# A change to a kernel

A Trainium2 kernel in raw Bass. Each change is traced through the code before it is run; then its result is given, and at the end why.

## The inputs

From the reference program:

~~~python
D_MODEL = 1024
BATCH = 1
SEQ = 512
DEPTH = 2
GLA_HEADS = 4
GLA_DK = D_MODEL // 2 // GLA_HEADS
GLA_DV = D_MODEL // GLA_HEADS
GLA_GATE_RANK = 16
GLA_TAU = 16.0
GLA_CHUNK = 64
SWA_HEADS = 16
SWA_KV_HEADS = 2
SWA_HD = 64
WINDOW = 128
SWA_BLOCK = 128
N_BUCKETS = 32
MAX_DISTANCE = 128
PEER_HEADS = 8
PEER_NKEYS = 128
PEER_NEXPERTS = PEER_NKEYS * PEER_NKEYS
PEER_QDIM = 256
PEER_TOPK = 16
PEER_TOKEN_BLOCK = 128
EPS = 1e-6
GLA_QK_W = GLA_HEADS * GLA_DK
GLA_V_W = GLA_HEADS * GLA_DV
SWA_Q_W = SWA_HEADS * SWA_HD
SWA_KV_W = SWA_KV_HEADS * SWA_HD
SPLIT_SIZES = (GLA_QK_W, GLA_QK_W, GLA_V_W, GLA_GATE_RANK, GLA_V_W, SWA_Q_W, SWA_KV_W, SWA_KV_W, D_MODEL, D_MODEL)
IN_W = GLA_QK_W * 2 + GLA_V_W * 2 + GLA_GATE_RANK + SWA_Q_W + SWA_KV_W * 2 + D_MODEL * 2
kernel_name = 'hybrid_gla_swa_peer_block'
_drawn_inputs = setup_inputs
def setup_inputs(seed: int = 0) -> dict:
    key = jax.random.key(seed)
    ks = jax.random.split(key, 21)
    f32 = jnp.float32
    nrm = lambda k, shape, s: jax.random.normal(k, shape, f32) * s
    L, D = DEPTH, D_MODEL
    return {
        'x': nrm(ks[0], (BATCH, SEQ, D), 1.0),
        'c': nrm(ks[1], (BATCH, D), 1.0),
        'w_ada': nrm(ks[2], (L, D, 6 * D), 0.5 * D ** -0.5),
        'b_ada': nrm(ks[3], (L, 6 * D), 0.02),
        'norm1_g': 1.0 + nrm(ks[4], (L, D), 0.02),
        'w_in': nrm(ks[5], (L, D, IN_W), D ** -0.5),
        'gla_gate_w2': nrm(ks[6], (L, GLA_GATE_RANK, GLA_QK_W), GLA_GATE_RANK ** -0.5),
        'gla_gate_b': nrm(ks[7], (L, GLA_QK_W), 0.1),
        'gla_norm_g': 1.0 + nrm(ks[8], (L, GLA_DV), 0.02),
        'swa_qnorm_g': 1.0 + nrm(ks[9], (L, SWA_HD), 0.02),
        'swa_knorm_g': 1.0 + nrm(ks[10], (L, SWA_HD), 0.02),
        'swa_sinks': nrm(ks[11], (L, SWA_HEADS), 0.5),
        'rel_bias': nrm(ks[12], (N_BUCKETS, SWA_HEADS), 0.2),
        'w_up_a': nrm(ks[13], (L, GLA_V_W, D), GLA_V_W ** -0.5),
        'w_up_b': nrm(ks[14], (L, SWA_Q_W, D), SWA_Q_W ** -0.5),
        'w_out': nrm(ks[15], (L, D, D), D ** -0.5),
        'norm2_g': 1.0 + nrm(ks[16], (L, D), 0.02),
        'peer_wq': nrm(ks[17], (L, D, PEER_HEADS * PEER_QDIM), D ** -0.5),
        'peer_subkeys': nrm(ks[18], (L, 2, PEER_NKEYS, PEER_QDIM // 2), (PEER_QDIM // 2) ** -0.5),
        'peer_u': nrm(ks[19], (L, PEER_NEXPERTS, D), D ** -0.5),
        'peer_v': nrm(ks[20], (L, PEER_NEXPERTS, D), 1.0),
    }
def setup_inputs(seed=0):
    import zlib
    import numpy as np
    out = dict(_drawn_inputs(seed))
    spreads = {}
    factors = {'gla_norm_g': 3.495, 'swa_qnorm_g': 7.51, 'swa_knorm_g': 6.515, 'swa_sinks': 53.692}
    for name, (base, spread) in spreads.items():
        noise = np.random.default_rng([zlib.crc32(name.encode()), seed]).standard_normal(out[name].shape)
        drawn = base * np.exp(spread * noise) if base else spread * noise
        out[name] = __import__('jax').numpy.asarray(drawn.astype(out[name].dtype))
    for name, factor in factors.items():
        out[name] = (out[name] * factor).astype(out[name].dtype)
    return out
~~~

## The kernel

This version passes the check below. Parts that the changes do not touch are left out, as marked.

~~~python
from contextlib import ExitStack
import numpy as np
import concourse.bass as bass
from concourse import mybir
ALU = mybir.AluOpType
ACT = mybir.ActivationFunctionType
F32 = mybir.dt.float32
F32R = mybir.dt.float32r
U32 = mybir.dt.uint32
AX_X = mybir.AxisListType.X
P = 128
DEPTH, SEQ, D = 2, 512, 1024
TT = SEQ // P
KC = D // P
# ... lines 15 to 20 left out
PH, NK, TOPK = 8, 128, 16
PICKS = PH * TOPK
DT = TT - 1
DSEQ = DT * P
VB = 6
RING = 8
SPLITS = 4
ROW0 = 9
FIRST_PAIRS = 6
EARLY_BANDS = 10
BAND_BANKS = (0, 1, 4, 5, 6, 7)
ROOTS = (8, 9, 0, 1, 2, 3, 4, 5, 6, 7)
ROOT_BANKS = (4, 5, 6, 7, 2, 3, 6, 7, 2, 3)
LOW0 = 28
# ... lines 35 to 40 stand in the diff
U_VE = U_U + NK
N_SPLIT = U_VE + NK
N_ADA1 = 2 * KC
N_ADA2 = N_ADA - N_ADA1
RAW = 4
FILL = [None if _i % 4 == 0 else U_MIXA + 3 + _i - _i // 4 for _i in range(SH)]
PER_ITEM = 12 * 3 * KC // SH
SWAPPED = {U_OUT - 3: U_OUT - 2, U_OUT - 2: U_OUT - 3}
def held(m):
    return SWAPPED[m] if m in SWAPPED else m
def streamed_at(m):
    return N_ADA2 * (m - 2) // (U_SQ - 2), N_ADA2 * (m - 1) // (U_SQ - 2)
ORDER_OF = []
for _l in range(DEPTH):
# ... lines 55 to 63 left out
    ORDER_OF.append(_o + [("w", m) for m in range(U_WQ + 2, N_SPLIT)])
START = [sum(len(o) for o in ORDER_OF[:_l]) for _l in range(DEPTH + 1)]
PLACE = [{u: START[_l] + p for p, u in enumerate(ORDER_OF[_l])} for _l in range(DEPTH)]
SLOT = [{u: p - NK * _l for u, p in PLACE[_l].items()} for _l in range(DEPTH)]
COPIES_M = 32
def copies_by(l, p):
    first, last = PLACE[l]["w", U_SQ] - START[l], PLACE[l]["w", U_MIXB] - START[l]
    return COPIES_M * min(max(p - first + 1, 0), last - first) // (last - first)
COLUMN_UNITS = ([(m, "act") for m in range(U_Q, U_V)] + [(m, "act") for m in range(U_SQ, U_MIXA)]
                + [(m, "act" if held(m) % 2 == 0 else "dve") for m in range(U_MIXA, U_OUT)]
                + [(m, "dve") for m in range(U_WQ, U_U)] + [(m, "act") for m in range(U_U, U_VE)])
ORDER = {m: n for n, (m, _) in enumerate(COLUMN_UNITS)}
DONE = {}
for _m, _e in COLUMN_UNITS:
    DONE[_m] = (_e, sum(1 for k, e in COLUMN_UNITS if e == _e and k <= _m))
ACT_DONE = sum(1 for _, e in COLUMN_UNITS if e == "act")
DVE_DONE = sum(1 for _, e in COLUMN_UNITS if e == "dve")
C_IDENT, C_IOTA, C_SCAN, C_CAUSAL, C_HEADS, C_ONES, N_CONST = 0, 128, 256, 768, 896, 1024, 1152
# ... lines 82 to 111 left out
def clears_by(l, p):
    first, last = PLACE[l]["w", U_SQ] - START[l], PLACE[l]["w", U_U - 8] - START[l]
    return CLEARS * min(max(p - first + 1, 0), last - first) // (last - first)
# ... lines 115 to 131 left out
def trunk(nc, stream, x_in, c_in, cols_in, rows_in, w2_in, sub_in, rel_in, onehot_in, mask_in, const_in,
          out):
    band_d = nc.dram_tensor("band_bias", (SH, P * 384), F32, kind="Internal").ap()
    act_d = nc.dram_tensor("expert_act", (NK * P * SEQ, 1), F32, kind="Internal").ap()
    act_units = act_d.rearrange("(i j t) o -> i j (t o)", i=NK, j=P)
# ... lines 137 to 141 left out
    def at(name, kb, shape, dt=F32):
        return nc.alloc_sbuf_tensor_at(name, shape, dt, offset=base + int(kb * 1024))
    x = at("x", 0, [P, TT, D])
    raw = at("raw", 16, [P, RAW, 1024])
    w_hi = at("w_hi", 32, [P, 2, 1024], F32R)
    w_lo = at("w_lo", 40, [P, 2, 1024], F32R)
    h_hi = at("h_hi", 48, [P, KC, SEQ], F32R)
    h_lo = at("h_lo", 64, [P, KC, SEQ], F32R)
# ... lines 150 to 156 left out
    Z = 95
# ... lines 158 to 206 left out
    cand = at("cand", Z + 64, [P, TT, 256])
    best = at("best", Z + 68, [P, TT, PH, TOPK])
    posi = at("posi", Z + 70, [P, TT, PH, TOPK], U32)
    half_i = at("half_i", Z + 72, [P, PICKS], U32)
    half_f = at("half_f", Z + 72.5, [P, PICKS])
    picked = at("picked", Z + 73, [P, 2, PICKS])
    gden = at("gden", Z + 74.5, [P, 16])
    match = at("match", Z + 76, [P, PH * TOPK, TOPK])
    pair_s = at("pair_s", Z + 84, [P, TT, 2, P])
    pair_t = at("pair_t", Z + 88, [P, TT, 2, TOPK])
    pair_i = at("pair_i", Z + 88.5, [P, TT, 2, TOPK], U32)
# ... lines 218 to 223 stand in the diff
    acts0 = at("acts0", Z + 25.5, [P, PICKS])
    gate_r = at("gate_r", Z + 26, [P, DT, PH, TOPK])
    gate_v = at("gate_v", Z + 28, [P, DT, PH, TOPK])
    gate_i = at("gate_i", Z + 29.5, [P, DT, PH, TOPK], U32)
    same = at("same", Z + 84, [P, DT * TOPK * (PICKS - TOPK)])
    gate_f = at("gate_f", Z + 106, [P, DT, PH, TOPK])
    zeros = at("zeros", Z + 100, [P, 512])
    g_hi = at("g_hi", Z + 0, [P, 2, 8, DSEQ], F32R)
    raw_more = at("raw_more", 48, [P, RING - RAW, 1024])
    w_hi_more = at("w_hi_more", 64, [P, SPLITS - 2, 1024], F32R)
    w_lo_more = at("w_lo_more", 72, [P, SPLITS - 2, 1024], F32R)
# ... lines 235 to 248 left out
    with ExitStack() as ctx:
        ps = ctx.enter_context(nc.psum_tensor("ps", [P, 8, 512], F32))
        def sem(name):
            return ctx.enter_context(nc.semaphore(name))
        raw_loaded = [sem(f"raw_loaded{b}") for b in range(RAW)]
        ada_used, hi_ready, lo_ready, unit_used = sem("ada_used"), sem("hi_ready"), sem("lo_ready"), sem("unit_used")
        c_loaded, ada_first_loaded = sem("c_loaded"), [sem(f"ada_first_loaded{b}") for b in range(KC)]
        band_loaded, mod_ready = sem("band_loaded"), sem("mod_ready")
        col_act, col_dve, row_done = sem("col_act"), sem("col_dve"), sem("row_done")
# ... lines 258 to 285 left out
        gel_stored = [sem("gel_stored0"), sem("gel_stored1")]
        ag_loaded, w_prod, w_hi_ready, w_ready = ([sem(f"ag_loaded{b}") for b in range(4)], sem("w_prod"),
                                                  sem("w_hi_ready"), sem("w_ready"))
        out_ready, out_stored, down_lo = sem("out_ready"), sem("out_stored"), sem("down_lo")
        tile_done, row_tile = sem("tile_done"), sem("row_tile")
        x_half, half_sq, xn_act = sem("x_half"), sem("half_sq"), sem("xn_act")
        down_stored, row_added = sem("down_stored"), sem("row_added")
        acts_got = [sem(f"acts_got{g}") for g in range(PH)]
        down_loaded = [sem(f"down_loaded{u}") for u in range(RING)]
        down_got = [sem(f"down_got{b}") for b in range(VB)]
        act_step, dve_step, fence = sem("act_step"), sem("dve_step"), sem("fence")
        w2_loaded = sem("w2_loaded")
        block = ctx.enter_context(nc.Block())
        def used(l, m):
# ... lines 300 to 305 stand in the diff
            return w_hi[:, n % SPLITS, :] if n % SPLITS < 2 else w_hi_more[:, n % SPLITS - 2, :]
        def down_low(n):
            return w_lo[:, n % SPLITS, :] if n % SPLITS < 2 else w_lo_more[:, n % SPLITS - 2, :]
        def logits_of(i):
            return logit[:, i % 3] if i % 3 < 2 else logit_2[:]
        def state_at(c, h):
            return state[:, c % 3, h, :] if c % 3 < 2 else state_2[:, h, :]
        def band_at(h):
            return band_a[:, h, :] if h < 10 else band_b[:, h - 10, :] if h < 15 else band_c[:, 0, :]
        def late_bands(c):
            return range(2 * c, 2 * c + 2) if 2 * c >= EARLY_BANDS else ()
# ... lines 317 to 319 left out
        def _(sp):
            def load(place, b):
                sp.dma_start(raw[:, b, :], stream[bass.ds(place, 1)].rearrange("o p f -> p (o f)")
                             ).then_inc(raw_loaded[b], 16)
            def load_split(l, m, b):
                sp.wait_ge(lo_ready, m + (l * U_VE - RAW + 1))
                load(m + (PLACE[l]["w", 0 + U_U] - U_U + N_ADA1), b)
            def load_down(l, n):
                if n < RAW:
                    sp.wait_ge(lo_ready, (l + 1) * U_VE - RAW + n + 1)
                elif n < RING:
                    sp.wait_ge(unit_used, used(l, U_VE - 1))
# ... lines 332 to 344 left out
            def load_listed(l, first, last):
                for p in range(first, last):
                    slot = SLOT[l][ORDER_OF[l][p]]
                    if p < RAW and l:
                        sp.wait_ge(down_lo, l * NK - RING + p + 1)
                    elif p >= RAW:
                        kind, k = ORDER_OF[l][p - RAW]
                        if kind == "w":
                            sp.wait_ge(lo_ready, l * U_VE + held(k) + 1)
                        else:
                            sp.wait_ge(ada_used, ada_count(l, k))
                    load(N_ADA1 + START[l] + p, slot % RAW)
# ... lines 357 to 381 left out
            for l in range(DEPTH):
                load_listed(l, 0 if l else 2, RAW)
                if l == 0:
                    bands = band_d.rearrange("h (p c) -> p h c", p=P)
                    load_listed(0, RAW, RAW + 2)
# ... lines 387 to 395 left out
                load_listed(l, RAW if l else RAW + 2, 2 * RAW)
# ... lines 397 to 400 left out
                load_listed(l, 2 * RAW, swa)
# ... lines 402 to 411 left out
                load_listed(l, swa, swa + RAW)
                at_item = swa + RAW
# ... lines 414 to 420 left out
                queries = PLACE[l]["w", U_WQ + RAW] - START[l]
# ... lines 422 to 424 left out
                load_listed(l, queries, queries + RAW)
                for m in range(U_WQ + 2 * RAW, U_U + 124):
                    load_split(l, m, m % RAW)
                    if 0 <= m - U_U < NK - COPIES_M:
                        copy_down(l, COPIES_M + m - U_U)
                def load_pair(pair, b):
                    src = bass.ds(pair * 2, 2)
                    sp.dma_start(a_in[:, b], act_units[src, :, P:SEQ].rearrange("i j t -> j i t")
# ... lines 433 to 437 left out
                load_split(l, U_U + 124, 0)
                for tt in range(DT):
                    sp.wait_ge(gate_put[tt], (l + 1) * PICKS * 16)
                for s in range(2):
                    sp.wait_ge(gel_stored[s], 16 * (l * (NK // 2) + 12) + 16)
                for b in range(4):
                    load_pair(b, b)
                for n in range(125, NK):
                    load_split(l, U_U + n, n % RAW)
                for n in range(RAW):
# ... lines 448 to 450 left out
                for n in range(RAW, RING):
                    load_down(l, n)
                for s in range(2):
                    sp.wait_ge(gel_stored[s], 16 + (l + 1) * (NK // 2) * 16)
# ... lines 455 to 465 left out
        def _(act):
            step = Chain(act, act_step)
            def copy(o, i):
                return act.activation(o, i, ACT.Copy)
            def split_at(l, m, r, s, b):
                act.wait_ge(raw_loaded[b], (r + 1) * 16)
                act.wait_ge(unit_used, used(l, m) - 2)
                copy(w_hi[:, s, :], raw[:, b, :]).then_inc(hi_ready, 1)
            def split_next(l, m):
                slot = SLOT[l]["w", held(m)]
                split_at(l, m, slot // RAW, m % 2, slot % RAW)
            def split_early(l, m):
                slot = SLOT[l]["w", m]
                act.wait_ge(raw_loaded[slot % RAW], (slot // RAW + 1) * 16)
                copy(w_hi[:, m, :], raw[:, slot % RAW, :]).then_inc(hi_ready, 1)
            def load_sqrt():
                act.activation(spare[:], const[:, C_ONES:C_ONES + 1], ACT.Sqrt)
            def split_down(l, n):
                act.wait_ge(down_loaded[n % RING], 16 * (l * (NK // RING) + n // RING + 1))
                act.wait_ge(unit_used, used(l, U_VE + n - SPLITS if n >= SPLITS else U_VE - 2 + min(n, 1)))
                copy(down_hi(n), down_raw(n)).then_inc(hi_ready, 1)
            def column_out(l, m, dst, func=ACT.Copy):
                act.activation(dst, ps[0:dst.shape[0], ORDER[m] % 2, :], func).then_inc(col_act, 1)
# ... lines 489 to 493 left out
            def rows_out(l, m):
# ... lines 495 to 498 left out
                for tt in range(TT):
                    if tt < TT - 1:
                        act.wait_ge(row_tile, (l * 4 + g) * (TT - 1) + tt + 1)
                    else:
                        act.wait_ge(unit_used, used(l, m))
                    act.activation(dst[:, tt, w], ps[:, 4 + tt, :], ACT.Copy if m < U_R else ACT.Silu).then_inc(row_done, 1)
            def after_unit(l, m):
                if m in (U_V + 3, U_V + 7, U_R + 3, U_R + 7):
                    rows_out(l, m)
                act.wait_ge(unit_used, used(l, m))
# ... lines 509 to 511 left out
                elif m < U_LR:
                    column_out(l, m, k_g[:, m - U_K, :])
                elif m == U_LR:
                    column_out(l, m, lrT[:])
                elif m in range(U_SQ, U_SV):
                    square(l, m)
                    column_out(l, m, qT_s[:, m - U_SQ, :] if m < U_SK else kT_s[:, m - U_SK, :])
                elif m == U_SV:
                    column_out(l, m, vT_s[:])
                elif m in range(U_MIXA, U_MIXB, 2):
# ... lines 522 to 525 left out
                elif held(m) in range(U_MIXB, U_OUT, 2):
# ... lines 527 to 541 left out
            def second_squares(k, first, last):
                for tt in range(first, last):
# ... lines 544 to 546 left out
            def first_norm():
                for h in range(EARLY_BANDS):
                    act.wait_ge(band_mm, h + 1)
                    copy(band_at(h), ps[:, BAND_BANKS[h % len(BAND_BANKS)], 0:384]).then_inc(band_out, 1)
# ... lines 551 to 561 left out
                for c in range(KC):
# ... lines 563 to 570 left out
                    copy(h_hi[:, c, :], hf[:, c % 4, :]).then_inc(hhi_ready, 1)
                    for h in late_bands(c):
                        act.wait_ge(band_mm, h + 1)
                        copy(band_at(h), ps[:, 2 + h % 2, 0:384]).then_inc(band_out, 1)
            def norm(k):
# ... lines 576 to 587 left out
                def upper(c):
# ... lines 589 to 592 left out
                    copy(h_hi[:, c, :], hf[:, c % 4, :]).then_inc(hhi_ready, 1)
# ... lines 594 to 600 left out
            def transposed_hi(dst, count):
                for c in range(KC):
                    act.wait_ge(tr_mm, count // 2 + c + 1)
                    copy(dst[:, c, :], ps[:, 4 + c % 4, :]).then_inc(tr_hi, 1)
            act.sem_inc(gel_stored[0], 16)
            act.sem_inc(gel_stored[1], 16)
# ... lines 607 to 615 left out
            for l in range(DEPTH):
# ... lines 617 to 637 left out
                def keep_tail(h):
                    act.wait_ge(tail_mm, l * GH + h + 1)
                    copy(ktail[:, h], ps[:, 0, :].rearrange("p (a b) -> p a b", a=TT)).then_inc(tail_ready, 1)
                for m in range(U_V, U_SQ):
# ... lines 642 to 645 left out
                    elif n in (1, 3, 5, 7):
# ... lines 647 to 665 left out
                def keep_pT(i):
# ... lines 667 to 669 left out
                    copy(pT[:, i % 2], ps[:, 6:8, :].rearrange("p a (b c) -> p (a b) c", b=4)).then_inc(pT_ready, 1)
# ... lines 671 to 681 left out
                def keep_ob(g):
                    act.wait_ge(os_mm, l * SH + 2 * g + 2)
                    copy(ob_hi[:, g, :], ps[:, 2 + g % 2, :]).then_inc(tr_hi, 1)
# ... lines 685 to 689 left out
                for i in range(SH + 1):
                    if i == 0:
                        after_unit(l, U_MIXA + 3)
                    elif FILL[i - 1]:
# ... lines 694 to 702 left out
                def keep_mixed(first, last):
                    for c in range(first, last):
                        act.wait_ge(mixed_sum, l * KC + c + 1)
                        copy(h_hi[:, c, :], mixedT[:, c, :]).then_inc(mixed_hi, 1)
# ... lines 707 to 723 left out
                copy(sub_hi[:], sub_raw[:]).then_inc(subhi_ready, 1)
                def keep_scores(n):
                    act.wait_ge(score_mm, l * 16 + n + 1)
                    copy(scores[:, :, n, :], ps[:, 2 + n % 2, :].rearrange("p (a b) -> p a b", a=TT)
                         ).then_inc(score_ready, 1)
                for m in range(U_WQ, U_U):
                    n = m - U_WQ
                    act.wait_ge(unit_used, used(l, m))
                    split_next(l, m + 2)
                    if n >= 2:
                        act.wait_ge(score_mm, l * 16 + n - 1)
                    copy(q_hi[:, n % 2, :], ps[:, ORDER[m] % 2, :]).then_inc(qhi_ready, 1)
# ... lines 736 to 756 stand in the diff
                        if e0 + b in EXP_AT:
                            g = EXP_AT.index(e0 + b)
                            act.wait_ge(gexp_in, l * 4 + g + 1)
                            picks = best[:, :, 2 * g:2 * g + 2, :]
                            act.activation(picks, picks, ACT.Exp).then_inc(gexp, 1)
                    return extra
# ... lines 763 to 770 stand in the diff
                experts(0, 4, 124, pair_hi)
                split_down(l, 2)
                split_down(l, 3)
                for n in range(NK - 1):
                    act.wait_ge(unit_used, used(l, U_VE + n))
                    if n + SPLITS < NK:
                        split_down(l, n + SPLITS)
                    elif l < DEPTH - 1 and n < NK - 2:
                        split_early(l + 1, n + SPLITS - NK)
                    if l < DEPTH - 1 and n == NK - 3:
                        load_sqrt()
                    for j in pairs_lowered_at(n + 2):
                        pair_hi(j)
                if l < DEPTH - 1:
                    first_squares(2 * l + 2)
# ... lines 786 to 791 stand in the diff
                pool.tensor_tensor(w_lo[:, s, :], raw[:, b, :], w_hi[:, s, :].bitcast(F32), ALU.subtract
                                   ).then_inc(lo_ready, 1)
            def fetch_act(k):
                pool.indirect_dma_start(out=acts0[:, k:k + 1], out_offset=None, in_=act_d,
                                        in_offset=bass.IndirectOffsetOnAxis(ap=e_act[:, k:k + 1], axis=0)
                                        ).then_inc(acts_got[k // TOPK], 16)
            def put_gate(l, n):
                h, tt, c = n // (DT * TOPK), n // TOPK % DT, n % TOPK
                if tt == 0 and c == 0:
                    pool.wait_ge(picked_ready, l * PH + h + 1)
                if c == 0 and h:
                    pool.wait_ge(gate_put[tt], 16 * (l * PICKS + h * TOPK))
                pool.indirect_dma_start(out=gate_d[l],
                                        out_offset=bass.IndirectOffsetOnAxis(ap=gate_i[:, tt, h, c:c + 1], axis=0),
                                        in_=gate_v[:, tt, h, c:c + 1], in_offset=None
                                        ).then_inc(gate_put[tt], 16)
            def fetch_row(l, k):
                if k >= VB:
                    pool.wait_ge(row_added, l * PICKS + k - VB + 1)
                pool.indirect_dma_start(out=down[k % VB][:], out_offset=None, in_=down_d[l],
                                        in_offset=bass.IndirectOffsetOnAxis(ap=e_row[:, k:k + 1], axis=0)
                                        ).then_inc(down_got[k % VB], 16)
            for l in range(DEPTH):
                for m in range(U_U):
                    if m in (U_WQ, U_WQ + 1) or (l == 0 and m < 2):
                        continue
                    if m == U_WQ + 2 or (l == 0 and m == 2):
                        pool.wait_ge(lo_ready, l * U_VE + m)
# ... lines 820 to 831 stand in the diff
                for s in range(2):
                    pool.wait_ge(gel_stored[s], 16 + (l + 1) * (NK // 2) * 16)
                for k in range(TOPK):
                    fetch_act(k)
                for k in range(PICKS):
                    fetch_row(l, k)
                    if k + TOPK < PICKS:
# ... lines 839 to 853 stand in the diff
                steps = [(kk, tt) for kk in range(2) for tt in range(tiles)]
                if by_tile:
                    steps = [(kk, tt) for tt in range(tiles) for kk in range(2)]
                for kk, tt in steps:
                    if free and kk == 0:
                        pe.wait_ge(free, before + tt + 1)
                    w = slice(kk * 512, kk * 512 + 512)
                    t = slice(tt * P, tt * P + P)
                    first, last = opens and q == 0 and kk == 0, closes and q == 3 and kk == 1
                    o = ps[:, bank0 + tt, :]
                    pe.matmul(o, sta_hi[:, 2 * q + kk, t], hi[:, w], start=first, stop=False)
                    pe.matmul(o, sta_hi[:, 2 * q + kk, t], lo[:, w], start=False, stop=False)
                    mm = pe.matmul(o, sta_lo[:, 2 * q + kk, t], hi[:, w], start=False, stop=last)
                    if by_tile and kk == 1 and tt < tiles - 1:
                        mm.then_inc(by_tile, 1)
                mm.then_inc(unit_used, 1)
            def column(l, m, mov_hi, mov_lo, width=P, arriving=None, before=0):
                pe.wait_ge(lo_ready, l * U_VE + m + 1)
                n = ORDER[m]
                if n >= 2:
                    eng, count = DONE[COLUMN_UNITS[n - 2][0]]
                    if eng == "act":
# ... lines 876 to 882 stand in the diff
                    if m == U_Q:
                        ready = dict(arriving=h_ready, before=2 * l * KC)
                    if m in range(U_MIXA + 1, U_MIXB, 2):
                        mov = (oa_hi, oa_lo)
                        if m == U_MIXA + 1:
                            ready = dict(arriving=tr_done, before=l * 2 * KC)
                    elif held(m) in range(U_MIXB + 1, U_OUT, 2):
                        mov = (ob_hi, ob_lo)
                        if m == U_MIXB + 1:
                            ready = dict(arriving=tr_done, before=l * 2 * KC + KC)
                    column(l, m, *mov, width=16 if m == U_LR else P, **ready)
                else:
                    j, q = (m - U_V) // 4, (m - U_V) % 4
                    pe.wait_ge(lo_ready, l * U_VE + m + 1)
                    row_unit(q, 4, w_hi[:, m % 2, :], w_lo[:, m % 2, :], h_hi, h_lo, by_tile=row_tile if q == 3 else None,
                             free=row_done if q == 0 and j else None, before=l * 16 + 4 * j - 4)
            def norm_chunk(k, c):
                if c >= 4:
                    pe.wait_ge(hf_act if c % 2 else hf_ready, k * 4 + (c - 4) // 2 + 1)
                for tt in range(TT):
                    if c == 0:
                        pe.wait_ge(*((xn_act, k + 1) if tt == 2 else (xn_ready, k * 3 + min(tt, 2) + 1)))
                    mm = pe.transpose(ps[:, 4 + c % 4, tt * P:(tt + 1) * P], xn[:, tt, c * P:(c + 1) * P], ident)
                mm.then_inc(xT_mm, 1)
# ... lines 907 to 909 left out
            def first_units():
# ... lines 911 to 923 left out
                for c in range(KC):
# ... lines 925 to 931 left out
                    if c == 0:
                        pe.wait_ge(lo_ready, 2)
                    w = slice(c * P, c * P + P)
                    for u in range(2):
                        o = ps[:, u, :]
                        pe.matmul(o, w_hi[:, u, w], h_hi[:, c, :], start=c == 0, stop=False)
                        pe.matmul(o, w_lo[:, u, w], h_hi[:, c, :], start=False, stop=False)
                        mm = pe.matmul(o, w_hi[:, u, w], h_lo[:, c, :], start=False, stop=c == KC - 1)
                        if c == KC - 1:
                            mm.then_inc(unit_used, 1)
            def transposed(src, count):
                for c in range(KC):
                    if c >= 4:
                        pe.wait_ge(tr_done, count + c - 3)
                    for tt in range(TT):
                        mm = pe.transpose(ps[:, 4 + c % 4, tt * P:(tt + 1) * P], src[:, tt, c * P:(c + 1) * P], ident)
                    mm.then_inc(tr_mm, 1)
            pe.sem_inc(unit_used, 2)
            pe.wait_ge(consts_loaded, 16 * 2)
            first_units()
            for l in range(DEPTH):
# ... lines 953 to 957 left out
                pe.wait_ge(col_act, l * ACT_DONE + DONE[U_LR][1])
# ... lines 959 to 963 left out
                def tail(h):
# ... lines 965 to 968 left out
                    for p in range(TT):
                        mm = pe.transpose(ps[:, 0, p * P:(p + 1) * P], k_g[:, h, p * P:(p + 1) * P], ident)
                    mm.then_inc(tail_mm, 1)
# ... lines 972 to 979 left out
                def updates(l, p, half):
# ... lines 981 to 983 left out
                    for h in (2 * half, 2 * half + 1):
                        for e in range(2 if p < TT - 1 else 1):
                            r = slice(64 * e, 64 * e + 64)
                            mm = pe.matmul(ps[:, 4 + e, h % 2 * 256:h % 2 * 256 + 256], ktail[r, h, p, :],
                                           v_g[r, p, h * DV:(h + 1) * DV], start=True, stop=True)
                    mm.then_inc(upd_mm, 1)
                for p in range(TT):
# ... lines 991 to 996 left out
                    for h in range(GH):
                        mm = pe.matmul(ps[:, 6, h * P:(h + 1) * P], kinv[:, h, p * P:(p + 1) * P],
                                       q_g[:, h, p * P:(p + 1) * P], start=True, stop=True)
                    mm.then_inc(attn_mm, 1)
# ... lines 1001 to 1017 left out
                    for h in range(GH):
# ... lines 1019 to 1025 left out
                        mm = pe.matmul(o[64:128], q_g[:, h, t0 + 64:t0 + 128], state_at(2 * p + 1, h), start=False, stop=True,
                                       skip_group_check=True)
                    mm.then_inc(o_mm, 1)
# ... lines 1029 to 1031 left out
                for b in range(TT):
                    mm = pe.transpose(ps[:, 3, b * P:(b + 1) * P], vT_s[:, b * P:(b + 1) * P], ident)
                mm.then_inc(vs_mm, 1)
# ... lines 1035 to 1038 left out
                def roots(first, last):
                    for n in range(first, last):
# ... lines 1041 to 1045 left out
                def logits(i):
# ... lines 1047 to 1049 left out
                    for b in (2 * half, 2 * half + 1):
                        for hh in range(2):
                            r, o = slice(HD * hh, HD * hh + HD), ps[:, 4 + hh, b % 2 * 256:b % 2 * 256 + 256]
                            q = qT_s[r, g, b * P:(b + 1) * P]
                            if b == 0:
                                mm = pe.matmul(o[:, 128:256], q, kT_s[r, g // 4, 0:P], start=True, stop=True)
                            else:
                                mm = pe.matmul(o, q, kT_s[r, g // 4, (b - 1) * P:(b + 1) * P], start=True, stop=True)
                    mm.then_inc(logit_mm, 1)
                def probs(i):
# ... lines 1060 to 1063 left out
                    for hh in range(2):
                        for j in range(1 - i % 2, 4):
                            mm = pe.transpose(ps[:, 6 + hh, j * P:j * P + P],
                                              lg[:, 2 * hh + j // 2, j % 2 * P:j % 2 * P + P], ident)
                    mm.then_inc(pT_mm, 1)
                def values(i):
# ... lines 1070 to 1074 left out
                    for b in (2 * half, 2 * half + 1):
                        for side in range(0 if b else 1, 2):
                            for hh in range(2):
                                o = ps[HD * hh:HD * hh + HD, 2 + g % 2, b * P:b * P + P]
                                mm = pe.matmul(o, v_s[:, b - 1 + side, kv], pT[:, i % 2, 4 * hh + b % 2 * 2 + side, :],
                                               start=side == 0 or b == 0, stop=side == 1, skip_group_check=True)
                    mm.then_inc(os_mm, 1)
                def fill(i):
                    for n in range(i * PER_ITEM, (i + 1) * PER_ITEM):
                        m, c, term = U_MIXA + 4 + n // (3 * KC), n // 3 % KC, n % 3
                        mov_hi, mov_lo = (oa_hi, oa_lo) if m % 2 != U_MIXA % 2 else (h_hi, h_lo)
                        bank = ORDER[m] % 2
                        o, w = ps[:, bank, :], slice(c * P, c * P + P)
                        if n % (3 * KC) == 0:
                            pe.wait_ge(lo_ready, l * U_VE + m + 1)
                            eng, count = DONE[COLUMN_UNITS[ORDER[m] - 2][0]]
                            if eng == "act":
                                pe.wait_ge(col_act, l * ACT_DONE + count)
                            else:
                                pe.wait_ge(col_dve, l * DVE_DONE + count)
                        if term == 0:
                            pe.matmul(o, w_hi[:, m % 2, w], mov_hi[:, c, :], start=c == 0, stop=False)
                        elif term == 1:
                            pe.matmul(o, w_lo[:, m % 2, w], mov_hi[:, c, :], start=False, stop=False)
                        else:
                            mm = pe.matmul(o, w_hi[:, m % 2, w], mov_lo[:, c, :], start=False, stop=c == KC - 1)
                            if c == KC - 1:
                                mm.then_inc(unit_used, 1)
# ... lines 1103 to 1122 left out
                for m in range(U_MIXB + 1, U_OUT):
                    unit(l, m)
                    if m == U_MIXB + 1:
                        pe.wait_ge(diag_ready, l + 1)
                        for j in range(16):
                            mm = pe.matmul(ps[:, 4 + j // 4, j % 4 * P:j % 4 * P + P], const[:, C_ONES:C_ONES + P],
                                           diag[:, j, :], start=True, stop=True)
                        mm.then_inc(grow_mm, 1)
                for m in range(U_OUT, U_WQ):
                    q, j = (m - U_OUT) % 4, (m - U_OUT) // 4
                    pe.wait_ge(lo_ready, l * U_VE + m + 1)
                    if j == 0:
                        pe.wait_ge(mixed_ready, l * KC + 2 * q + 2)
                    row_unit(q, 4, w_hi[:, m % 2, :], w_lo[:, m % 2, :], h_hi, h_lo, by_tile=tile_done if q == 3 else None,
                             free=row_dve if q == 0 and j else None, before=l * TT)
                norm(2 * l + 1)
                def score(n):
# ... lines 1140 to 1145 left out
                    for tt in range(TT):
                        t = slice(tt * P, tt * P + P)
                        o = ps[:, 2 + n % 2, t]
                        pe.matmul(o, q_hi[:, n % 2, t], sub_hi[:, k], start=True, stop=False)
                        pe.matmul(o, q_hi[:, n % 2, t], sub_lo[:, k], start=False, stop=False)
                        mm = pe.matmul(o, q_lo[:, n % 2, t], sub_hi[:, k], start=False, stop=True)
                    mm.then_inc(score_mm, 1)
                for n in range(16):
                    column(l, U_WQ + n, h_hi, h_lo, arriving=None if n else h_ready, before=(2 * l + 1) * KC)
                    if n:
                        score(n - 1)
                def experts(i, n, first, extra=None):
                    for b in range(4):
# ... lines 1159 to 1170 stand in the diff
                            pe.wait_ge(w_ready, g * 4 + (l * 64 + u + 1))
                        pe.wait_ge(down_lo, g * 8 + (l * NK + u + 1))
                        row_unit(u % 4, 2 + u // 4 * DT, down_hi(u), down_low(u), g_hi[:, s], g_lo[:, s], DT, opens, closes,
                             tile_done if closes and u == 7 else None)
                sum_group(0, 0, opens=True)
                sum_group(1, 1)
                with pe.Fori(1, 7) as i:
                    sum_group(i * 2, 0)
                    sum_group(i * 2 + 1, 1)
                sum_group(14, 0)
                sum_group(15, 1, closes=True)
        @block.vector
        def _(dve):
# ... lines 1184 to 1232 left out
            def lower(l, m, b):
                dve.wait_ge(hi_ready, l * N_SPLIT + m + 1)
                tt_op(w_lo[:, b, :], raw[:, SLOT[l]["w", held(m)] % RAW, :], w_hi[:, b, :].bitcast(F32), ALU.subtract
                      ).then_inc(lo_ready, 1)
            def query_lower(l, b):
                lower(l, U_WQ + b, b)
            def norm_lo(k, c):
                dve.wait_ge(hhi_ready, k * KC + c + 1)
                tt_op(h_lo[:, c, :], hf[:, c % 4, :], h_hi[:, c, :].bitcast(F32), ALU.subtract).then_inc(h_ready, 1)
            def transposed_lo(dst, hi, count):
                for c in range(KC):
                    dve.wait_ge(tr_hi, count + c + 1)
                    tt_op(dst[:, c, :], ps[:, 4 + c % 4, :], hi[:, c, :].bitcast(F32), ALU.subtract).then_inc(tr_done, 1)
# ... lines 1246 to 1250 left out
            def streamed_modulation(l, n, silu):
                slot = SLOT[l]["a", n]
                dve.wait_ge(raw_loaded[slot % RAW], 16 * (slot // RAW + 1))
                modulation_unit(raw[:, slot % RAW, :], silu, n)
# ... lines 1255 to 1265 left out
            def modulation(l, first, count, ready):
                dve.wait_ge(ada_used, ready)
                w = slice(first, first + count)
                step(tt_op(mod[:, w], mod[:, w], cols[:, l, V_BADA + first:V_BADA + first + count], ALU.add))
                a, v = (8, V_N1) if first == 0 else (32, V_N2)
                step(dve.scalar_tensor_tensor(out=mod[:, a:a + 8], in0=mod[:, a:a + 8], scalar=1.0,
                                              in1=cols[:, l, v:v + 8], op0=ALU.add, op1=ALU.mult))
            def decay_of(l, h):
# ... lines 1274 to 1277 left out
                step(tt_op(tmp[:, 2, :], tmp[:, 1, :], soft_of(h), ALU.subtract))
# ... lines 1279 to 1282 left out
                tt_op(tmp[:, 4, :].rearrange("p (c t) -> p c t", t=CHUNK), last, chunks, ALU.subtract).then_inc(decay, 1)
# ... lines 1284 to 1291 left out
            def gated_a(l, c):
                m = U_MIXA + 2 * c + 1
                dve.wait_ge(unit_used, used(l, m))
                dve.wait_ge(col_act, l * ACT_DONE + DONE[m - 1][1])
                tt_op(mixedT[:, c, :], ps[:, ORDER[m] % 2, :], sig_a[:, c % 2, :], ALU.mult).then_inc(col_dve, 1)
            for l in range(DEPTH):
# ... lines 1298 to 1369 left out
                def rooted(first, last):
                    for n in range(first, last):
# ... lines 1372 to 1378 left out
                def ob_lower(g):
                    dve.wait_ge(tr_hi, l * 2 * KC + KC + g + 1)
                    tt_op(ob_lo[:, g, :], ps[:, 2 + g % 2, :], ob_hi[:, g, :].bitcast(F32), ALU.subtract
# ... lines 1382 to 1433 left out
                def mixed_lower(first, last):
                    for c in range(first, last):
                        dve.wait_ge(mixed_hi, l * KC + c + 1)
                        tt_op(h_lo[:, c, :], mixedT[:, c, :], h_hi[:, c, :].bitcast(F32), ALU.subtract
                              ).then_inc(mixed_ready, 1)
                for c in range(KC):
                    if c == 6:
                        mixed_lower(0, 6)
                    elif c == 7:
                        mixed_lower(6, 7)
                    m = held(U_MIXB + 2 * c + 1)
                    dve.wait_ge(unit_used, used(l, m))
                    dve.wait_ge(col_act, l * ACT_DONE + DONE[held(U_MIXB + 2 * c)][1])
# ... lines 1447 to 1449 left out
                    dve.wait_ge(col_dve, l * DVE_DONE + DONE[m][1])
# ... lines 1451 to 1460 left out
                for m in range(U_OUT, U_WQ):
                    if (m - U_OUT) % 4 == 3:
                        dh = (m - U_OUT) // 4
                        w = slice(dh * 512, dh * 512 + 512)
                        for tt in range(TT):
                            if tt < TT - 1:
                                dve.wait_ge(tile_done, l * (2 * TT - 2 + DT - 1) + dh * (TT - 1) + tt + 1)
                            else:
                                dve.wait_ge(unit_used, used(l, m))
# ... lines 1470 to 1477 left out
                dve.wait_ge(x_ready, (2 * l + 1) * TT)
                norm(2 * l + 1)
                query_lower(l, 1)
                if l < DEPTH - 1:
                    modulation(l + 1, 0, N_ADA1, ada_count(l, N_ADA1 - 1))
                dve.wait_ge(subhi_ready, l + 1)
                tt_op(sub_lo[:], sub_raw[:], sub_hi[:].bitcast(F32), ALU.subtract).then_inc(sub_ready, 1)
                lowered = LOW0
                def lower_next():
                    nonlocal lowered
                    if lowered == LOW0:
# ... lines 1489 to 1496 stand in the diff
                        ins = dve.max(tops(j)[:, 0:8], vals(j))
                    settle(ins)
                    between()
                    for j in range(count):
                        ins = dve.match_replace(rest_v(j), tops(j)[:, 0:8], vals(j), LOWEST)
                    settle(ins)
                    between()
                    for j in range(count):
                        ins = dve.max(tops(j)[:, 8:16], rest_v(j))
                        dve.max_index(idx(j)[:, 0:8], tops(j)[:, 0:8], vals(j))
                    settle(ins)
# ... lines 1508 to 1519 left out
                for m in range(U_WQ, U_U):
                    n = m - U_WQ
                    dve.wait_ge(qhi_ready, l * 16 + n + 1)
                    tt_op(q_lo[:, n % 2, :], ps[:, ORDER[m] % 2, :], q_hi[:, n % 2, :].bitcast(F32), ALU.subtract
# ... lines 1524 to 1540 left out
                def choose(g, between=lambda: None):
# ... lines 1542 to 1544 left out
                    tt_op(best[:, :, hs, :], best[:, :, hs, :], tops.unsqueeze(3).to_broadcast([P, TT, 2, TOPK]), ALU.subtract
# ... lines 1546 to 1612 left out
                while lowered < 124:
# ... lines 1614 to 1618 left out
                def pair_lo(j):
                    g, kk = j // 4, j % 4
                    dve.wait_ge(w_hi_ready, l * 64 + j + 1)
                    tt_op(g_lo[:, g % 2, 2 * kk:2 * kk + 2, :], a_in[:, kk], g_hi[:, g % 2, 2 * kk:2 * kk + 2, :].bitcast(F32),
                          ALU.subtract).then_inc(w_ready, 1)
                def split_down(n):
                    dve.wait_ge(hi_ready, l * N_SPLIT + U_VE + n + 1)
                    tt_op(down_low(n), down_raw(n), down_hi(n).bitcast(F32), ALU.subtract).then_inc(down_lo, 1)
# ... lines 1627 to 1645 left out
                split_down(0)
                pair_lo(2)
                split_down(1)
                pair_lo(3)
                rows_n = 0
                for n in range(NK):
                    if n + 2 < NK:
                        split_down(n + 2)
                    if n == ROW0:
                        dve.wait_ge(col_act, (l + 1) * ACT_DONE)
# ... lines 1656 to 1666 left out
                    if n == NK - 4:
                        dve.wait_ge(unit_used, used(l, U_VE + NK - 5))
# ... lines 1669 to 1676 left out
                for tt in range(1, TT):
                    if tt < TT - 1:
                        dve.wait_ge(tile_done, l * (2 * TT - 2 + DT - 1) + 2 * TT - 2 + tt)
                    else:
                        dve.wait_ge(unit_used, used(l, U_VE + NK - 1))
# ... lines 1682 to 1687 left out
def lay_out(x, c, w_ada, b_ada, norm1_g, w_in, gla_gate_w2, gla_gate_b, gla_norm_g, swa_qnorm_g, swa_knorm_g,
# ... lines 1689 to 1703 left out
    at = np.cumsum([0, 512, 512, 1024, 16, 1024, 1024, 128, 128, 1024, 1024])
    for l in range(DEPTH):
# ... lines 1706 to 1712 left out
        split = np.concatenate(units)
        for (kind, k), place in PLACE[l].items():
            if kind == "a":
                stream[N_ADA1 + place] = ada_units[l if k >= N_ADA1 else l + 1, k]
            elif k < U_U:
                stream[N_ADA1 + place] = split[k]
        o = N_ADA1 + PLACE[l]["w", U_U]
# ... lines 1720 to 1745 left out
~~~

## The check

Each version is built for the chip and then run in the instruction-level simulator with its race detector on. The run must end, and the outputs must be finite and agree with the reference within bounds. A version can fail by a data race, a semaphore race, a deadlock, NaN or inf, wrong values, a read of memory that it has not written, or a refusal by the build. The simulator fills memory that was never written with NaN and refuses most reads of bytes that still belong to an earlier tile.

## Change 1, to the kernel above

~~~diff
--- before.py
+++ after.py
@@ -35,6 +35,7 @@
 SCATTER0 = 12
 EXP_AT = (7, 18, 31, 47)
 CLEARS = 48
+LAST4 = NK - 4
 N_ADA = 6 * KC
 U_Q, U_K, U_LR, U_V, U_R, U_SQ, U_SK, U_SV, U_MIXA, U_MIXB = 0, 4, 8, 9, 17, 25, 33, 35, 36, 52
 U_OUT, U_WQ, U_U = 68, 76, 92
@@ -218,6 +219,9 @@
     pair_r = at("pair_r", Z + 89, [P, TT, 2, P])
     e_id = at("e_id", Z + 75, [P, TT, 32])
     shift = at("shift", Z + 75.5, [P, DT, 32])
+    w_hi_up = at("w_hi_up", Z + 36, [P, 2, 1024], F32R)
+    w_lo_up2 = at("w_lo_up2", Z + 44, [P, 1024], F32R)
+    w_lo_up3 = at("w_lo_up3", Z + 108, [P, 1024], F32R)
     e_act = at("e_act", Z + 24, [P, PICKS], U32)
     e_row = at("e_row", Z + 24.5, [P, PICKS], U32)
     gate0 = at("gate0", Z + 25, [P, PICKS])
@@ -300,6 +304,12 @@
             return l * N_SPLIT + m + 3
         def ada_count(l, n):
             return N_ADA1 + l * N_ADA + (n - N_ADA1 if n >= N_ADA1 else N_ADA2 + n) + 1
+        def up_slot(u):
+            return u % 4 if u < LAST4 else u % 2
+        def up_hi(u):
+            return w_hi[:, up_slot(u), :] if up_slot(u) < 2 else w_hi_up[:, up_slot(u) - 2, :]
+        def up_lo(u):
+            return (w_lo[:, 0, :], w_lo[:, 1, :], w_lo_up2[:], w_lo_up3[:])[up_slot(u)]
         def down_raw(n):
             return raw[:, n % RING, :] if n % RING < RAW else raw_more[:, n % RING - RAW, :]
         def down_hi(n):
@@ -736,21 +746,28 @@
                     if n:
                         keep_scores(n - 1)
                 keep_scores(15)
+                def split_up(i, n, u):
+                    act.wait_ge(raw_loaded[u % RAW], (i * (n // RAW) + ((SLOT[l]["w", U_U] + u) // RAW + 1)) * 16)
+                    copy(up_hi(u), raw[:, u % RAW, :]).then_inc(hi_ready, 1)
                 def experts(i, n, first, extra=None):
                     for b in range(4):
-                        mm = i * n + (U_U + first + b)
-                        act.wait_ge(unit_used, used(l, mm))
-                        if first + b + 2 < NK:
-                            split_at(l, mm + 2, i * (n // RAW) + (SLOT[l]["w", U_U] + first + b + 2) // RAW, b % 2,
-                                     (b + 2) % RAW)
-                        else:
-                            split_down(l, first + b + 2 - NK)
-                        act.wait_ge(gel_stored[b % 2], i * (n * 8) + 16 * (l * NK + first + b - b % 2) // 2 + 16)
+                        u = first + b
+                        act.wait_ge(unit_used, used(l, i * n + (U_U + u)))
+                        act.wait_ge(gel_stored[b % 2], i * (n * 8) + 16 * (l * NK + u - b % 2) // 2 + 16)
                         act.activation(gel[:, b % 2, :], ps[:, b % 2, :], ACT.Gelu_apprx_tanh).then_inc(col_act, 1)
+                        if u == 0:
+                            split_up(i, n, 2)
+                            split_up(i, n, 3)
+                        if u < LAST4 - 2:
+                            split_up(i, n, u + 4)
+                        elif LAST4 <= u < NK - 2:
+                            split_up(i, n, u + 2)
+                        elif u >= NK - 2:
+                            split_down(l, u + 2 - NK)
                         if extra:
                             extra(b)
-                        act.wait_ge(col_act, i * n + (l * ACT_DONE + DONE[U_U][1] + first + b))
-                        act.dma_start(act_units[bass.ds(i * n + (first + b), 1)].rearrange("o j t -> j (o t)"),
+                        act.wait_ge(col_act, i * n + (l * ACT_DONE + DONE[U_U][1] + u))
+                        act.dma_start(act_units[bass.ds(i * n + u, 1)].rearrange("o j t -> j (o t)"),
                                       gel[:, b % 2, :]).then_inc(gel_stored[b % 2], 16)
                 def gate_exp(e0):
                     def extra(b):
@@ -763,8 +780,9 @@
                 experts(0, 4, 0)
                 for e0 in range(4, 52, 4):
                     experts(0, 4, e0, gate_exp(e0))
-                with act.Fori(13, 31) as i:
+                with act.Fori(13, 30) as i:
                     experts(i, 4, 0)
+                experts(0, 4, 120)
                 def pair_hi(j):
                     act.wait_ge(w_prod, l * 64 + j + 1)
                     copy(g_hi[:, j // 4 % 2, j % 4 * 2:j % 4 * 2 + 2, :], a_in[:, j % 4]).then_inc(w_hi_ready, 1)
@@ -786,6 +804,9 @@
                     second_squares(2 * l + 2, 0, TT)
         @block.gpsimd
         def _(pool):
+            def split_up(l, i, n, u):
+                pool.wait_ge(hi_ready, i * n + (l * N_SPLIT + U_U + u + 1))
+                pool.tensor_tensor(up_lo(u), raw[:, u % RAW, :], up_hi(u).bitcast(F32), ALU.subtract).then_inc(lo_ready, 1)
             def split(hi, b, s=None):
                 s = b % 2 if s is None else s
                 pool.wait_ge(hi_ready, hi + 1)
@@ -820,12 +841,12 @@
                     split(l * N_SPLIT + m, SLOT[l]["w", held(m)] % RAW, m % 2)
                 with pool.Fori(0, SCATTER0 // RAW) as i:
                     for b in range(RAW):
-                        split(i * RAW + (l * N_SPLIT + U_U + b), b)
+                        split_up(l, i, RAW, b)
                 pool.wait_ge(gate_cleared, (l + 1) * CLEARS * 16)
                 lowered = SCATTER0
                 for n in range(DT * PICKS):
                     if n % 2 == 0 and lowered < LOW0:
-                        split(l * N_SPLIT + U_U + lowered, lowered % RAW)
+                        split_up(l, 0, RAW, lowered)
                         lowered += 1
                     put_gate(l, n)
                 pool.wait_ge(down_stored, (l + 1) * NK * 16)
@@ -839,15 +860,15 @@
                         fetch_act(k + TOPK)
         @block.tensor
         def _(pe):
-            def column_unit(m, bank, s, mov_hi, mov_lo, width=P, arriving=None, before=0):
+            def column_unit(bank, sta_hi, sta_lo, mov_hi, mov_lo, width=P, arriving=None, before=0):
                 o = ps[0:width, bank, :]
                 for c in range(KC):
                     if arriving:
                         pe.wait_ge(arriving, before + c + 1)
                     w = slice(c * P, c * P + width)
-                    pe.matmul(o, w_hi[:, s, w], mov_hi[:, c, :], start=c == 0, stop=False)
-                    pe.matmul(o, w_lo[:, s, w], mov_hi[:, c, :], start=False, stop=False)
-                    mm = pe.matmul(o, w_hi[:, s, w], mov_lo[:, c, :], start=False, stop=c == KC - 1)
+                    pe.matmul(o, sta_hi[:, w], mov_hi[:, c, :], start=c == 0, stop=False)
+                    pe.matmul(o, sta_lo[:, w], mov_hi[:, c, :], start=False, stop=False)
+                    mm = pe.matmul(o, sta_hi[:, w], mov_lo[:, c, :], start=False, stop=c == KC - 1)
                 mm.then_inc(unit_used, 1)
             def row_unit(q, bank0, hi, lo, sta_hi, sta_lo, tiles=TT, opens=True, closes=True, by_tile=None, free=None,
                          before=0):
@@ -876,7 +897,7 @@
                         pe.wait_ge(col_act, l * ACT_DONE + count)
                     else:
                         pe.wait_ge(col_dve, l * DVE_DONE + count)
-                column_unit(m, n % 2, m % 2, mov_hi, mov_lo, width, arriving, before)
+                column_unit(n % 2, w_hi[:, m % 2, :], w_lo[:, m % 2, :], mov_hi, mov_lo, width, arriving, before)
             def unit(l, m):
                 if m in ORDER:
                     mov, ready = (h_hi, h_lo), {}
@@ -1159,12 +1180,13 @@
                         e = i * n + (first + b)
                         pe.wait_ge(lo_ready, e + (l * U_VE + U_U + 1))
                         pe.wait_ge(col_act, e + (l * ACT_DONE + DONE[U_U][1] - 2))
-                        column_unit(None, b % 2, b % 2, h_hi, h_lo)
+                        column_unit(b % 2, up_hi(first + b), up_lo(first + b), h_hi, h_lo)
                         if extra:
                             extra(b)
                 experts(0, 4, 0, lambda b: score(15) if b == 0 else None)
-                with pe.Fori(1, NK // 4) as i:
+                with pe.Fori(1, LAST4 // 4) as i:
                     experts(i, 4, 0)
+                experts(0, 4, LAST4)
                 def sum_group(g, s, opens=False, closes=False):
                     for u in range(8):
                         if u < 4:
@@ -1489,8 +1511,8 @@
                         dve.wait_ge(lo_ready, l * U_VE + U_U + LOW0)
                     if lowered < NK:
                         dve.wait_ge(hi_ready, l * N_SPLIT + U_U + lowered + 1)
-                        tt_op(w_lo[:, lowered % 2, :], raw[:, lowered % RAW, :], w_hi[:, lowered % 2, :].bitcast(F32),
-                              ALU.subtract).then_inc(lo_ready, 1)
+                        tt_op(up_lo(lowered), raw[:, lowered % RAW, :], up_hi(lowered).bitcast(F32), ALU.subtract
+                              ).then_inc(lo_ready, 1)
                         lowered += 1
                 def top16(vals, rest_v, tops, idx, count, between=lambda: None):
                     for j in range(count):
~~~

### Trace

1. Hunks in order.
- `LAST4 = NK - 4` is 124.
- New SBUF views: `w_hi_up` (Z+36 to Z+44), `w_lo_up2` (Z+44 to Z+48) and `w_lo_up3` (Z+108 to Z+112).
- `up_slot`, `up_hi`, `up_lo`: four weight slots for expert units below 124, two for 124 to 127.
- Scalar queue: a new `split_up`. `experts` now does the gelu first and splits four units ahead. The loop `Fori(13, 31)` becomes `Fori(13, 30)` plus a static `experts(0, 4, 120)`. Touches `hi_ready`, `raw_loaded`, `raw`, `up_hi`.
- GpSimd queue: `split_up` replaces `split` for units 0 to 27. Touches `lo_ready`, `up_lo`.
- Tensor queue: `column_unit` takes its stationary operands as arguments. The expert loop is `Fori(1, 31)` plus `experts(0, 4, 124)`.
- Vector queue: `lower_next` uses `up_lo` and `up_hi`.

2. Space and operands. `w_hi_up` is 2 x 1024 x 4 = 8192 bytes, and each low buffer is 4096 bytes. The printed neighbours `cand` (Z+64), `gate_i` (ending at Z+31) and `gate_f` (Z+106 to Z+107.5) stay clear. The highest byte is 95 + 112 = 207 KiB above `base`. The lines with `base`, `scores`, `a_in`, `g_lo` and `gel` are left out, so neither the total nor those overlaps can be formed. Every new operand is SBUF, so GpSimd touches no PSUM.

3. Entry to the experts. Units 0 and 1 are split by `split_next(l, m + 2)` at m = 90 and 91, into `w_hi[:, 0]` and `w_hi[:, 1]`. `up_slot(0)` = 0 and `up_slot(1)` = 1, so those match. With U_U = 92 and the old buffer index `(b + 2) % RAW`, unit u sits in `raw[:, u % 4]`, which `split_up` also uses.

4. Unit 0, static call `experts(0, 4, 0)`. The wait is `used(l, 92)` = l·N_SPLIT + 95. `unit_used` starts at 2, so 95 in layer 0 means units 0 to 92 are complete, that is, expert 0. The queue then splits experts 2, 3 and 4. Expert 4 overwrites slot 0, whose reader, expert 0, is finished. `keep_scores(15)` stands before it on this queue, so `score(15)` has ended. At u = 1, 2, 3 come experts 5, 6, 7, each into the slot of the unit just used. `hi_ready` counts one per expert in order, as `l * N_SPLIT + U_U + u + 1` expects. This part holds.

5. Static calls with e0 = 4 to 48. Here `first` is e0, so u = 4 to 51 and `if u == 0:` is false. Each unit issues one split, of u + 4. At the end, u = 51 splits 55, so every expert through 55 has been split once.

6. Can the earlier look-ahead hang? At u the scalar queue needs raw unit u + 4. `load_split` waits for `lo_ready` to count unit u as lowered, and unit u has already been used. At u = 7 it needs raw 11 before the exponential; raw 11 needs only expert 7 lowered. At u = 121 it needs raw 125, which the sync queue issues after `gate_put` is complete. The picks for that need the exponentials at 7, 18, 31 and 47, all earlier. No cycle appears in the printed lines.

7. First trip of the scalar loop: `with act.Fori(13, 30) as i: experts(i, 4, 0)`. Here `first` is 0 and `u = first + b`, so in the loop body u is the Python number 0, 1, 2, 3; the real unit is 4·i + u. Is `if u == 0:` then true in the body? Yes, at b = 0. The body therefore contains `split_up(i, n, 2)` and `split_up(i, n, 3)`, and runs them on every trip.

8. Values at i = 13, unit 52. The queue has waited for unit 52 to be used. `split_up(13, 4, 2)` names expert 54, already split at u = 50. Its wait is `raw_loaded[2] >= (13 + (SLOT + 2)//4 + 1) * 16`, the count of expert 54's load, long met. So `copy(up_hi(2), raw[:, 2, :])` runs again, into `w_hi_up[:, 0, :]`. The next one repeats expert 55 into `w_hi_up[:, 1, :]`. Then `split_up(i, n, 4)` does the intended expert 56.

9. Does anything order the repeated write against its readers? The tensor queue runs expert 54 after `lo_ready` reaches it and `col_act` shows the gelu of expert 52, which the scalar queue issues before the repeat. Expert 54 may start while the repeated copy is writing its stationary operand; no wait on `hi_ready` stands between, and `lo_ready` for 54 followed the first copy only. The Vector `lower_next` for expert 54 reads `up_hi(54)` and waits only for the first copy's count. Neither reader is ordered with the second write: nothing closes this.

10. The raw side is no better. Once expert 54 is lowered, `load_split` for expert 58 may refill `raw[:, 2, :]`, as its only wait is `lo_ready`. The repeated scalar read of that buffer is unordered with the DMA write. If 58 has landed, expert 54's high part becomes expert 58's.

11. The count is spoilt as well. Each trip adds 2 + 4 = 6 to `hi_ready` instead of 4. Trips 13 to 29 are 17, so the surplus is 34 per layer. On trip 13, after the two repeats, `hi_ready` already stands for experts 56 and 57. `lower_next` for 56 can then read `up_hi(56)` before or during the real copy, another unordered pair. These waits are "at least", so a surplus blocks nothing. All increments to `hi_ready` come from the scalar queue in order, so this is not two engines meeting one wait.

12. Remaining places. Tensor loop: 0 to 3, then trips 1 to 30 cover 4 to 123, then 124 to 127, which is 128 units; slots b in the loop and u % 2 in the last four. The scalar static call at 120 issues 124 and 125 at u = 120 and 121, then nothing at 122 and 123; 126 and 127 follow at 124 and 125, and `split_down(l, 0)` at 126. In GpSimd's `Fori(0, 3)` body, `split_up(l, i, RAW, b)` issues one per unit. These close.

13. Weighing. The repeated splits of step 7 lie in the emitted loop body and run on every trip of both layers. They leave copies into `w_hi_up` unordered with the tensor and Vector reads, and a `raw` read unordered with the refilling DMA. Wrong numbers could follow in later units and layer 1, but the race detector would meet the unordered pair at units 52 to 56 first. Overlaps with buffers in unseen lines remain open and do not change this. The forecast is a data race.

Verdict before the run: it fails with a data race (chance of passing: 4 in 100).

### Result

The version failed with a data race.

~~~text
RaceCondition: Single-core race (core 0)
READ(raw_50) without proper synchronization with prior op WRITE(raw_50) that updates raw_loaded2 to 800, but this READ only waited on raw_loaded2 >= 784. The prior op is SDMA packets on HWDGE queue of SP (qSPDynamicHW) engines 0,1,2,3,4,5,6,7,8,9,10,11,12,13,14,15 (#374 on engine 0).
Prior Instruction I-751 :  SP DMACopy wait:S[lo_ready]>=147 out=[dt.float32@raw_50_set+2048:[[4096, 128], [1, 1024]]] in=[dt.float32@in_stream_dram_set+28049408:[[1024, 128], [1, 1024]]] queue=qSPDynamicHW mode=Copy oob_is_err=True cce_op=AluOpType.bypass single_packet=False ant_dge_precooked=True  update:S[raw_loaded2]+=16
Current Instruction I-3929 : ACT Activation wait:S[raw_loaded2]>=R[Activation_tmp_3926] out=[dt.float32r@w_hi_up_130_set:[[2048, 128], [1, 1024]]] in=[dt.float32@raw_50_set+2048:[[4096, 128], [1, 1024]], 0, 1, 0] func=ActivationFunctionType.Copy  update:S[hi_ready]++1
~~~

## Trying a fix

Steps 7, 8 and 10 found it. The read waiting for `raw_loaded2 >= 784` into `w_hi_up` is expert 54's repeated split; the write to 800, behind `lo_ready>=147`, is expert 58's load. The two opening splits must be issued only by the static first call.

~~~diff
--- before.py
+++ after.py
@@ -750,5 +750,5 @@
                     act.wait_ge(raw_loaded[u % RAW], (i * (n // RAW) + ((SLOT[l]["w", U_U] + u) // RAW + 1)) * 16)
                     copy(up_hi(u), raw[:, u % RAW, :]).then_inc(hi_ready, 1)
-                def experts(i, n, first, extra=None):
+                def experts(i, n, first, extra=None, opens=False):
                     for b in range(4):
                         u = first + b
@@ -756,5 +756,5 @@
                         act.wait_ge(gel_stored[b % 2], i * (n * 8) + 16 * (l * NK + u - b % 2) // 2 + 16)
                         act.activation(gel[:, b % 2, :], ps[:, b % 2, :], ACT.Gelu_apprx_tanh).then_inc(col_act, 1)
-                        if u == 0:
+                        if opens and b == 0:
                             split_up(i, n, 2)
                             split_up(i, n, 3)
@@ -778,5 +778,5 @@
                             act.activation(picks, picks, ACT.Exp).then_inc(gexp, 1)
                     return extra
-                experts(0, 4, 0)
+                experts(0, 4, 0, opens=True)
                 for e0 in range(4, 52, 4):
                     experts(0, 4, e0, gate_exp(e0))
~~~

The loop body now issues only the split of u + 4, so `hi_ready` gains four per trip and no refilled `raw` buffer is read again. The order in the first static call is unchanged. The remaining risk is a hidden overlap: `load_pair` may start once expert 120 is lowered, while slots 2 and 3 still serve experts 122 and 123, and the place of `a_in` is not printed. A pass is still the likelier outcome. Chance of passing: 77 in 100.

The patched version passed the check.

The run confirms the repair in the simulator; the patched version was not run on a chip. It cures the fault: each expert is split once, with no wait added and no part of the change given up. No other printed place needs it, since `u < LAST4 - 2` is true for the body's 0 to 3 and should be. The forecast's overlap with `a_in` rested on left-out lines; the check reported none.

## Why change 1 failed

`if u == 0:` is Python, evaluated only while the loop body is built, so it cannot tell trips apart. Before the change the helper had no first-unit case and split each expert exactly once, so the refill's wait for `lo_ready` covered the buffer's last read. A chip could be harmed: the Trainium skill's architecture page says engines meet only through semaphores, so expert 58's bytes can become expert 54's high part.

The trace in hindsight. The trace's forecast was right. Step 7 decided it, by seeing that `u` is a Python number in the loop body; steps 8 and 10 reached the very pair that the message names.

Step 9's unordered pairs on `w_hi_up` and step 11's surplus of 17 × 2 = 34 per layer are not reported by the message. Both follow from the same two repeated calls, which the patched version no longer emits in the loop.

Step 2 left overlaps open because of left-out lines; the patched version keeps the same buffers and passed, which settles them for the simulator only. Step 6's absence of a hang is borne out there as well.

To carry over. When a first-trip special case is written as a Python test inside a helper that is also called from a `Fori` body, work out the value the test has while the body is built: if it is true there, the special case runs on every trip, and if it is false there, on none.
